# A change to a kernel

A Trainium2 kernel in raw Bass. Each change is traced through the code before it is run; then its result is given, and at the end why.

## The inputs

From the reference program:

~~~python
D_MODEL = 1024
BATCH = 1
SEQ = 512
DEPTH = 2
CHUNK = 64
N_MIXERS = 2
HEAD_DIM_GDN = 128
N_HEADS_GDN = D_MODEL // HEAD_DIM_GDN
GDN_DIM = N_HEADS_GDN * HEAD_DIM_GDN
CONV_K = 4
HEAD_DIM_FOX = 64
N_HEADS_FOX = D_MODEL // HEAD_DIM_FOX
FOX_DIM = N_HEADS_FOX * HEAD_DIM_FOX
Q_BLOCK = 128
N_GROUPS = 4
EXPERTS_PER_GROUP = 8
TOP_K = 2
D_EXPERT = D_MODEL // 4
EPS = 1e-6
kernel_name = 'hybrid_gdn_fox_hmoe_adaln'
_drawn_inputs = setup_inputs
def setup_inputs(seed: int = 0) -> dict:
    key = jax.random.key(seed)
    ks = jax.random.split(key, 24)
    nrm = lambda k, shape, s: jax.random.normal(k, shape, jnp.float32) * s
    n_a = (DEPTH + 1) // N_MIXERS
    n_b = DEPTH // N_MIXERS
    gdn_in = 4 * GDN_DIM + 2 * N_HEADS_GDN
    fox_in = 4 * FOX_DIM + N_HEADS_FOX
    dt = jnp.exp(jax.random.uniform(ks[7], (n_a, N_HEADS_GDN), jnp.float32,
                                    minval=math.log(1e-3), maxval=math.log(1e-1)))
    return {
        'x': nrm(ks[0], (BATCH, SEQ, D_MODEL), 1.0),
        'c': nrm(ks[1], (BATCH, D_MODEL), 1.0),
        'ada_w': nrm(ks[2], (DEPTH, D_MODEL, 6 * D_MODEL), 0.5 * D_MODEL ** -0.5),
        'ada_b': nrm(ks[3], (DEPTH, 6 * D_MODEL), 0.02),
        'gdn_w_in': nrm(ks[4], (n_a, D_MODEL, gdn_in), D_MODEL ** -0.5),
        'gdn_conv': nrm(ks[5], (n_a, CONV_K, 3 * GDN_DIM), CONV_K ** -0.5),
        'gdn_a_log': jnp.log(jax.random.uniform(ks[6], (n_a, N_HEADS_GDN), jnp.float32, minval=1.0, maxval=16.0)),
        'gdn_dt_bias': dt + jnp.log(-jnp.expm1(-dt)),
        'gdn_norm': 1.0 + nrm(ks[8], (n_a, HEAD_DIM_GDN), 0.02),
        'gdn_w_out': nrm(ks[9], (n_a, GDN_DIM, D_MODEL), GDN_DIM ** -0.5),
        'fox_w_in': nrm(ks[10], (n_b, D_MODEL, fox_in), D_MODEL ** -0.5),
        'fox_b_f': 3.0 + nrm(ks[11], (n_b, N_HEADS_FOX), 0.5),
        'fox_q_norm': 1.0 + nrm(ks[12], (n_b, HEAD_DIM_FOX), 0.02),
        'fox_k_norm': 1.0 + nrm(ks[13], (n_b, HEAD_DIM_FOX), 0.02),
        'fox_w_out': nrm(ks[14], (n_b, FOX_DIM, D_MODEL), FOX_DIM ** -0.5),
        'moe_w_group': nrm(ks[15], (DEPTH, D_MODEL, N_GROUPS), D_MODEL ** -0.5),
        'moe_b_group': nrm(ks[16], (DEPTH, N_GROUPS), 0.01),
        'moe_w_router': nrm(ks[17], (DEPTH, D_MODEL, N_GROUPS * EXPERTS_PER_GROUP), D_MODEL ** -0.5),
        'moe_b_router': nrm(ks[18], (DEPTH, N_GROUPS * EXPERTS_PER_GROUP), 0.01),
        'moe_w_gate_up': nrm(ks[19], (DEPTH, N_GROUPS, EXPERTS_PER_GROUP, D_MODEL, 2 * D_EXPERT), D_MODEL ** -0.5),
        'moe_w_down': nrm(ks[20], (DEPTH, N_GROUPS, EXPERTS_PER_GROUP, D_EXPERT, D_MODEL), D_EXPERT ** -0.5),
        'final_norm': 1.0 + nrm(ks[21], (D_MODEL,), 0.02),
    }
def setup_inputs(seed=0):
    import zlib
    import numpy as np
    out = dict(_drawn_inputs(seed))
    spreads = {}
    factors = {'gdn_norm': 6.449,
     'fox_b_f': 21.624,
     'fox_q_norm': 33.433,
     'fox_k_norm': 30.823,
     'moe_b_group': 30.096,
     'moe_b_router': 26.563,
     'final_norm': 7.515}
    for name, (base, spread) in spreads.items():
        noise = np.random.default_rng([zlib.crc32(name.encode()), seed]).standard_normal(out[name].shape)
        drawn = base * np.exp(spread * noise) if base else spread * noise
        out[name] = __import__('jax').numpy.asarray(drawn.astype(out[name].dtype))
    for name, factor in factors.items():
        out[name] = (out[name] * factor).astype(out[name].dtype)
    return out
~~~

## The kernel

This version passes the check below. Parts that the changes do not touch are left out, as marked.

~~~python
from contextlib import ExitStack
import numpy as np
import concourse.bass as bass
from concourse import mybir
F32 = mybir.dt.float32
F32R = mybir.dt.float32r
I32 = mybir.dt.int32
ALU = mybir.AluOpType
ACT = mybir.ActivationFunctionType
AX_X = mybir.AxisListType.X
P = 128
T, D = 512, 1024
NT, KD = T // P, D // P
H = 8
NG, EPG = 4, 8
NE = NG * EPG
DE = 256
CONV = 4
LEVELS = 7
# ... lines 20 to 27 left out
MIX_W = 16 * H // 2 + 16
C = 64
# ... lines 30 to 56 left out
ITEMS, RANK_AT, BASE, CAP = expert_plan()
NI, NP = len(ITEMS), len(RANK_AT)
ENDS = [max(s for s in range(NI) if p in ITEMS[s]) for p in range(NP)]
NO_ROW = 8192
GDN, FOX = 0, 1
def ds(i, n):
    return bass.ds(i, n)
class Link:
    def __init__(self, eng, sem, passed=None):
        self.eng, self.sem, self.base, self.k, self.passed = eng, sem, 0, 0, passed
# ... lines 67 to 83 left out
def build(nc, x, rows, ada_w, ada_b, gdn_w, gdn_ab, gdn_a_log, gdn_dt_bias, gdn_w_out,
          fox_w, fox_f, fox_b_f, fox_w_out, moe_rout_w, moe_rout_b, moe_w_gate_up, moe_w_down, final_norm, out):
    ctx = ExitStack()
    with ctx:
# ... lines 88 to 93 left out
        def sem(name):
            return ctx.enter_context(nc.semaphore(name))
        def sems(name, n):
            return [sem(f"{name}{i}") for i in range(n)]
        ada_rows = nc.dram_tensor("ada_rows", (12, 4, ADA_W), F32, kind="Internal").ap()
        ada_row = lambda i: ada_rows[i:i + 1].rearrange("a j c -> a (j c)")
# ... lines 100 to 104 left out
        X = sb("X", [P, NT, D])
        hT_at = sb_next()
        hT = sb("hT", [P, KD, T])
        wr_at = sb_next()
        Wr = sb("Wr", [P, 4, KD, 512])
# ... lines 110 to 113 left out
        Dr = sb("Dr", [P, 2, 2048])
        shift_scale = sb("shift_scale", [P, 2, D])
        shiftB, scaleB = shift_scale[:, 0, :], shift_scale[:, 1, :]
        gateB = sb("gateB", [P, D])
        ident = sb("ident", [P, P])
        ones = sb("ones", [P, P])
        upto = sb("upto", [P, P])
        before = sb("before", [P, P])
        halves = sb("halves", [P, P])
        negmask = sb("negmask", [P, LEVELS, P])
# ... lines 124 to 134 left out
        fW = sb("fW", [P, KD, 2 * H])
# ... lines 136 to 143 left out
        modc = sb("modc", [P, 2, KD])
        ss = sb("ss", [P, NT])
        rstd = sb("rstd", [P, NT])
# ... lines 147 to 150 left out
        AR = 33 * 512
        arena = sb("arena", [P, AR])
# ... lines 153 to 171 left out
        hrow = [cv(D) for _ in range(2)]
# ... lines 173 to 190 left out
        S = cv(P)
# ... lines 192 to 214 left out
        xgT = [cv(4, P) for _ in range(2)]
        sg = [cv(P) for _ in range(2)]
        ac = [cv(P) for _ in range(2)]
        acT = [cv(P) for _ in range(2)]
        yo = [cv(512) for _ in range(2)]
# ... lines 220 to 231 left out
        gm, gz, gp, m1, m2, e21, w1, w2 = (cv(NT) for _ in range(8))
# ... lines 233 to 255 left out
        nextra = cv(1, dt=I32)
        sidx = cv(4, 1, dt=I32)
# ... lines 258 to 265 stand in the diff
        small_in, small2_in = sem("small_in"), sem("small2_in")
        x_in = sem("x_in")
# ... lines 268 to 271 left out
        dve_link, act_link, pool_link = sem("dve_link"), sem("act_link"), sem("pool_link")
# ... lines 273 to 276 left out
        h_mod, ab_ps = sem("h_mod"), sem("ab_ps")
        ada_ps, ada_rowok = sem("ada_ps"), sem("ada_rowok")
        ada_out = sems("ada_out", 2)
        bc_in = sem("bc_in")
        gate_in = sem("gate_in")
        mix_w = sems("mix_w", 2)
# ... lines 283 to 286 left out
        n_rs, n_h, n_tr, n_ta, n_tb = sem("n_rs"), sem("n_h"), sem("n_tr"), sem("n_ta"), sem("n_tb")
# ... lines 288 to 294 left out
        decay_ps, decay_act, decay_dve = sem("decay_ps"), sem("decay_act"), sem("decay_dve")
# ... lines 296 to 299 left out
        v_ps, k_ps, kq_ps = sem("v_ps"), sem("k_ps"), sem("kq_ps")
        vb_ok, kd_ok, at_ok, qkt_ok, xt_ok = sem("vb_ok"), sem("kd_ok"), sem("at_ok"), sem("qkt_ok"), sem("xt_ok")
# ... lines 302 to 308 stand in the diff
        cum_out, cb_in, cbt_ok = sem("cum_out"), sem("cb_in"), sem("cbt_ok")
        sc_ps, sc_ok, pr_ok, pn_ok, pt_ps, pt_ok, pv_ps = (sem(n) for n in ("sc_ps", "sc_ok", "pr_ok", "pn_ok", "pt_ps", "pt_ok", "pv_ps"))
# ... lines 311 to 313 left out
        y_in = ada_first
        slots_ps = sem("slots_ps")
        fin_ok = sem("fin_ok")
        M = {n: sem(f"moe_{n}") for n in ("xt_ps", "xt", "gu_ps", "sg", "ac", "at_ps", "at", "dn_ps", "yo", "cp_g", "cp_s")}
        M["xg"] = sems("moe_xg", 4)
        M["y"] = sems("moe_y", 2)
        M["done"] = sem("moe_done")
        more_free = sem("more_free")
        more_pe, more_dve, more_act = sem("more_pe"), sem("more_dve"), sem("more_act")
        more_cp = sems("more_cp", 2)
        more_xg = [sems(f"more_xg{i}_", 2) for i in range(2)]
        more_up, more_down, more_y = sems("more_up", 2), sems("more_down", 2), sems("more_y", 2)
# ... lines 326 to 329 left out
        def _(sp):
            pairs = [0, 0]
            def load(dst, src, s, slow=False):
                sp.dma_start(dst, src, allow_slow_non_contiguous=slow).then_inc(s, 16)
# ... lines 334 to 337 left out
            def section_loads(w, h, slot, s):
                load(Wr[:, slot].rearrange("p k n -> p (k n)"), w[ds(h, 1)].rearrange("a p n -> p (a n)"), s)
# ... lines 340 to 357 left out
            def expert_load(i, e, slot):
                load(up_rows[slot], moe_w_gate_up[i, ds(e, 1)].rearrange("a p n -> p (a n)"), moe_w[slot])
# ... lines 360 to 381 left out
            def after_projection(layer):
                sp.wait_ge((proj_ps, fpj_ps)[layer], 4 * H)
                out_load((gdn_w_out, fox_w_out)[layer], 1, 1, mix_w[1])
                if layer == 0:
                    load(X[:], x.rearrange("a (n p) d -> p (a n) d", p=P), x_in)
# ... lines 387 to 393 stand in the diff
                out_load(gdn_w_out, 0, 0, mix_w[0])
            ada_loads(0, (0, 1))
# ... lines 396 to 403 left out
            def sublayer_rows(layer):
# ... lines 405 to 407 left out
                if layer == 1:
                    sp.wait_ge(wo_ok, WO)
                for j in range(2):
                    load(modq[:, layer, j, :], ada_row(layer * 6 + 3 + j)[0].rearrange("(k p) -> p k", p=P), modq_in, slow=True)
                load(gateB[:], ada_row(layer * 6 + 2)[0].partition_broadcast(P), gate_in)
                if layer == 0:
                    sp.wait_ge(ot_ok, H)
                else:
# ... lines 416 to 421 stand in the diff
                if i == 0:
                    sp.wait_ge(ada_part, ADA_PER_HEAD * ADA_HEADS)
# ... lines 424 to 439 stand in the diff
                    down_load(i, e, e)
                def expert_at(p):
                    return sp.value_load(order_i[0:1, RANK_AT[p]:RANK_AT[p] + 1], min_val=0, max_val=NE - 1)
                sp.wait_ge(idx_ok, 4 * i + 2)
                for s in range(NI):
                    for p in range(FIRST, NP):
                        if ENDS[p - SLOTS] == s:
                            e = expert_at(p)
                            sp.wait_ge(m["gu_ps"], B + s + 1)
                            expert_load(i, e, p % SLOTS)
                    for p in range(FIRST, NP):
                        if ENDS[p - SLOTS] == s - 1:
# ... lines 452 to 467 stand in the diff
                        up_more(es[u], u)
# ... lines 469 to 472 left out
                with sp.If(n_p > 1):
                    with sp.Fori(1, n_p) as j:
                        es = pair_of(j)
                        for u in range(2):
                            sp.wait_ge(more_pe, so_far(pairs, i, j) * 8 + (3 + u))
                            up_more(es[u], u)
                        for u in range(2):
                            sp.wait_ge(more_pe, so_far(pairs, i, j) * 8 + (6 + 2 * u))
                            down_more(es[u], u)
                with sp.Else():
                    sp.nop()
# ... lines 484 to 489 stand in the diff
                             y_in[n])
            sublayer_rows(0)
            experts(0)
# ... lines 493 to 505 stand in the diff
            def bias_rows(p):
                after(sp, cbt_ok, p * 2)
                load(cbS.rearrange("p a t -> p (a t)"),
                     cum_rows[ds(p * 2, 2), :].rearrange("a t -> (a t)").partition_broadcast(P), cb_in)
# ... lines 510 to 523 left out
            sp.wait_ge(M["dn_ps"], 2 * NI)
# ... lines 525 to 531 left out
        def _(pe):
            pairs = [0, 0]
            mm = nc.tensor.matmul
# ... lines 535 to 540 stand in the diff
                    hT_ready(phase, n - 2)
                for k in range(KD):
                    last = tr(PS[2 + 2 * (n % 2) + k // 4][:, (k % 4) * P:(k % 4) * P + P],
                              hrow[n % 2][:, k * P:k * P + P], ident[:])
                last.then_inc(n_tr, 1)
            def hT_ready(phase, n):
                pe.wait_ge(n_ta, 4 * phase + n + 1)
                pe.wait_ge(n_tb, 4 * phase + n + 1)
            def narrow(phase, tiles, w, width):
                for n in tiles:
                    hT_ready(phase, n)
                    if phase % 2 and n == 0:
                        pe.wait_ge(r_pos, 4 * (phase // 2) + 1)
                    for k in range(KD):
                        last = mm(PS[6][:, n * width:(n + 1) * width], tile(hT[:, k, :], n), w[:, k, :],
                                  start=(k == 0), stop=(k == KD - 1))
                return last
# ... lines 558 to 729 left out
            def step(s, slot):
                delta(s - 1, lambda a, b: project(s, slot, a, b), 1 - slot)
# ... lines 732 to 770 left out
            def experts(i):
# ... lines 772 to 789 left out
                def gate_up_parts(out_bank, rows_t, w):
                    for k in range(KD):
                        at = rows_t[:, k % 4, C * (k // 4):C * (k // 4) + C]
                        for g in range(2):
                            last = mm(out_bank[C * g:C * g + C, 0:DE], at, w[:, k, g * DE:g * DE + DE], start=(k == 0), stop=(k == KD - 1))
                    return last
                def down_parts(out_bank, act_t, w):
                    for k in range(2):
                        for g in range(2):
                            last = mm(out_bank[C * g:C * g + C, :], act_t[:, C * k:C * k + C],
                                      w[:, k * D + g * 512:k * D + g * 512 + 512], start=(k == 0), stop=(k == 1))
                    return last
# ... lines 802 to 866 left out
                pe.wait_ge(m["yo"], B + NI)
                if i == 0:
                    pe.sem_inc(more_pe, 8)
                with pe.If(n_p > 0):
                    with pe.Fori(0, n_p) as j:
                        jj = so_far(pairs, i, j)
                        for u in range(2):
# ... lines 874 to 898 stand in the diff
                for n in range(NT):
                    for a in range(n + 1):
                        last = mm(tile(PS[5], n)[0:w16, :], lf[:, a * w16:(a + 1) * w16], (upto if a == n else ones)[:],
                                  start=(a == 0), stop=(a == n))
                last.then_inc(decay_ps, 1)
            def project_pair(p, slot, a, b):
                for f in range(a, b):
                    m, k = f // KD, f % KD
                    if m == 0:
                        pe.wait_ge(w_lo_pool, p * KD + (2 * KD + k + 1))
                    if m == 0 and isinstance(p, int) and p == 0:
                        pe.wait_ge(h_lo, KD + k + 1)
                    if k == 0:
                        after(pe, fev, p * 4 + (m - 1))
                    last = mm3(PS[m % 2][:], Whi[:, slot * KD + k, m * P:m * P + P], Wlo[:, slot * KD + k, m * P:m * P + P],
                               hHi[:, k, :], hLo[:, k, :], k)
                    if k == KD - 1:
                        last.then_inc(fpj_ps, 1)
            def attend(p, fill):
# ... lines 918 to 936 left out
                for qt in range(NT):
# ... lines 938 to 956 left out
                    for n in range(qt + 1):
                        for a in range(2):
# ... lines 959 to 965 stand in the diff
            def pair_step(s, slot):
                attend(s - 1, lambda a, b: project_pair(s, slot, a, b))
# ... lines 968 to 975 left out
        def _(act):
            pairs = [0, 0]
            A = nc.scalar.activation
            link = Link(act, act_link)
            eps_ap, one_ap = eps_c[:, 0:1], eps_c[:, 1:2]
            def cp(dst, src):
                return nc.scalar.copy(dst, src)
            def log_exp_tables():
                nc.scalar.preload_act_table_set("natural_log_exp_and_others")
            def rsqrt(dst, src, scale, bias, tmp=None):
# ... lines 986 to 995 stand in the diff
            def h_parts(phase):
                act.wait_ge(n_h, 4 * phase + NT)
                if phase:
                    act.wait_ge(x_out, 16 * NT)
                act.wait_ge(n_tb, 4 * phase + NT)
                act.wait_ge(n_ta, 4 * phase + NT)
                for k in range(KD):
                    cp(hHi[:, k, :], hT[:, k, :]).then_inc(h_hi, 1)
            def rstd_tile(phase, n):
                link(A(sq_junk, X[:, n, :], ACT.Square, accum_out=ss[:, n:n + 1]))
# ... lines 1006 to 1030 stand in the diff
            act.wait_ge(small_in, 16 * 4)
            act.wait_ge(cols_ok, 2)
            A(cact[:], cols[:, 96:104], ACT.Silu).then_inc(act_setup, 1)
# ... lines 1034 to 1040 left out
            act.wait_ge(mix_w[0], 16)
            weights_hi(0, range(KD))
            act.wait_ge(n_h, NT)
            for k in range(KD):
                act.wait_ge(h_mod, k + 1)
                cp(hHi[:, k, :], hT[:, k, :]).then_inc(h_hi, 1)
            act.wait_ge(small2_in, 16 * 6)
            link(A(nega[:], nega[:], ACT.Exp))
            nc.scalar.mul(nega[:], nega[:], -1.0).then_inc(act_setup, 1)
# ... lines 1050 to 1064 left out
            def delta(d, s, take, par, w_n=None):
                act.wait_ge(k_ps, d + 1)
                for n in range(NT):
                    ins = A(aT[:, n * P:n * P + P], PS[3][:, n * P:n * P + P], ACT.Square, accum_out=ssk[:, n:n + 1])
# ... lines 1069 to 1126 left out
            def step(s, slot, w_n=None):
                delta(s - 1, s, lambda m: take_product(s, m), (slot + 1) % 2, w_n)
# ... lines 1129 to 1146 left out
            def experts(i):
                m = M
                B = i * NI
# ... lines 1150 to 1152 left out
                A(e21, e21, ACT.Exp).then_inc(r_e, 1)
                def silu(e, u):
                    act.wait_ge(m["gu_ps"], e + (B + 1))
                    if not isinstance(e, int) or e >= 2:
                        act.wait_ge(m["ac"], e + (B - 1))
                    A(sg[u], PS[u][:, 0:P], ACT.Silu).then_inc(m["sg"], 1)
                def act_turned(e, u):
                    act.wait_ge(m["at_ps"], e + (B + 1))
# ... lines 1161 to 1197 stand in the diff
                        for u in range(2):
                            act.wait_ge(more_pe, jj * 8 + (11 + u))
                            A(sg[u], PS[u][:, 0:P], ACT.Silu).then_inc(more_act, 1)
# ... lines 1201 to 1210 stand in the diff
                log_exp_tables()
            experts(0)
# ... lines 1213 to 1216 left out
            A(tf2, tf2, ACT.Ln, bias=one_ap).then_inc(decay_act, 1)
            def take_pair(p, m):
                act.wait_ge(fpj_ps, p * 4 + (m + 1))
                if m < 2:
# ... lines 1221 to 1223 left out
                    ins = cp(qkr[m], PS[m][:])
                elif m == 2:
                    after(act, vt_ps, p)
                    ins = cp(vT, PS[0][:])
                else:
                    after(act, sgt_ok, p)
                    ins = A(eg, PS[1][:], ACT.Exp, scale=-1.0)
# ... lines 1231 to 1282 left out
        def _(dve):
            pairs = [0, 0]
            TT, TS, STT = nc.vector.tensor_tensor, nc.vector.tensor_scalar, nc.vector.scalar_tensor_tensor
# ... lines 1286 to 1295 left out
            TS(negtri[:], upto[:], -1.0, -NEG, ALU.add, ALU.mult)
            for l in range(LEVELS):
                link(TS(xl, xi, l, None, ALU.logical_shift_right))
                link(TS(xf, xl, 1.0, -1.0, ALU.is_equal, ALU.mult))
# ... lines 1300 to 1306 stand in the diff
                if n >= 2:
                    if phase % 2:
                        dve.wait_ge(hr_out[n % 2], 16 * (2 * (phase // 2) + n // 2))
                    else:
                        dve.wait_ge(n_tr, 4 * phase + n - 1)
                link(STT(out=hrow[n % 2], in0=X[:, n, :], scalar=rstd[:, n:n + 1], in1=scaleB, op0=ALU.mult, op1=ALU.mult))
# ... lines 1313 to 1318 stand in the diff
                if n >= 2:
                    dve.wait_ge(n_tr, n - 1)
                TS(hrow[n % 2], X[:, n, :], rstd[:, n:n + 1], None, ALU.mult).then_inc(n_h, 1)
# ... lines 1322 to 1331 left out
            link(TS(of_k(modc[:, 1, :]), made[:, 1], 1.0, None, ALU.add))
            dve.wait_ge(n_ta, NT)
            for k in range(KD):
                TS(hT[:, k, :], hT[:, k, :], modc[:, 1, k:k + 1], modc[:, 0, k:k + 1], ALU.mult, ALU.add).then_inc(h_mod, 1)
# ... lines 1336 to 1343 stand in the diff
            dve.wait_ge(ab_ps, KD)
            dve.wait_ge(small2_in, 16 * 6)
# ... lines 1346 to 1356 left out
            dve.wait_ge(decay_ps, 1)
# ... lines 1358 to 1361 left out
            TS(nbeg, nbeg, -1.0, None, ALU.mult).then_inc(decay_dve, 1)
# ... lines 1363 to 1365 left out
            def conv(s, m, taps_now=range(CONV)):
                src = cin[m % 2]
                for j in taps_now:
# ... lines 1369 to 1373 left out
                    else:
                        ins = STT(out=qkv[m], in0=src[:, j:j + T], scalar=tap, in1=qkv[m], op0=ALU.mult, op1=ALU.add)
# ... lines 1376 to 1379 left out
            def exponents(d):
                dve.wait_ge(gb_ps, d + 1)
                for n in range(NT):
                    cs = slice(n * P, n * P + P)
                    ins = STT(out=dT[:, cs], in0=PS[2][:, cs], scalar=gc[:, ds(d * NT + n, 1)], in1=negtri[:],
# ... lines 1385 to 1394 left out
            def delta(d, s, par, split=True):
# ... lines 1396 to 1402 left out
                for n in range(NT):
                    cs = slice(n * P, n * P + P)
                    ins = STT(out=aT[:, cs], in0=product(n, 1), scalar=bj[:, n:n + 1], in1=dT[:, cs], op0=ALU.mult, op1=ALU.mult)
# ... lines 1406 to 1409 left out
                for n in range(NT):
                    cs = slice(n * P, n * P + P)
                    ins = STT(out=qkT[:, cs], in0=product(n, 0), scalar=rk[:, n:n + 1], in1=dT[:, cs], op0=ALU.mult, op1=ALU.mult)
# ... lines 1413 to 1467 left out
            def out_projection(layer):
                phase = 2 * layer + 1
                dve.wait_ge(modq_in, 32 * (layer + 1))
                link(TS(modq[:, layer, 1, :], modq[:, layer, 1, :], 1.0, None, ALU.add))
                dve.wait_ge(slots_ps, 4 * layer + 1)
                TT(routB[:, layer, :], routB[:, layer, :], PS[3][:, 0:NG + NE], ALU.add)
                for k in range(KD):
# ... lines 1475 to 1481 stand in the diff
                    dve.wait_ge(wo_ps, layer * 2 * NT + u + 1)
                    if u > 0:
                        dve.wait_ge(wo_ok, layer * WO + u)
                    link(TT(ymul, PS[u % 2][:], gateB[:, cs], ALU.mult))
                    TT(X[:, n, cs], X[:, n, cs], ymul, ALU.add).then_inc(wo_ok, 1)
# ... lines 1487 to 1496 left out
            def route(i):
# ... lines 1498 to 1501 left out
                for n in range(NT):
                    ins = STT(out=lg[:, n, :], in0=PS[6][:, n * (NG + NE):(n + 1) * (NG + NE)], scalar=rstd[:, n:n + 1], in1=routB[:, i, :],
# ... lines 1504 to 1642 left out
            def experts(i):
                m = M
                B = i * NI
                def rows(e, u):
                    dve.wait_ge(m["xt_ps"], e + (B + 1))
                    if not isinstance(e, int) or e >= 2:
                        dve.wait_ge(m["gu_ps"], e + (B - 1))
                    cpv(xgT[u].rearrange("p k j -> p (k j)"), PS[2 + u][:]).then_inc(m["xt"], 1)
                def product(e, u):
                    dve.wait_ge(m["sg"], e + (B + 1))
# ... lines 1653 to 1662 stand in the diff
                step(0, 0)
                item_rows()
                step(1, 1)
                place_in(FIRST, NI, 4 * i + 2)
# ... lines 1667 to 1672 stand in the diff
                more_places()
                step(5, 1)
# ... lines 1675 to 1678 left out
                step(7, 3)
                slot_table(4 * i + 4, NI, NI + MORE)
                step(8, 0)
# ... lines 1682 to 1693 stand in the diff
                        for u in range(2):
# ... lines 1695 to 1727 stand in the diff
            out_projection(0)
# ... lines 1729 to 1735 stand in the diff
            link(TS(tf2, tf1, -1.0, None, ALU.mult))
# ... lines 1737 to 1743 stand in the diff
                STT(out=qh, in0=qkr[0], scalar=cols[:, 105:106], in1=sqr[0], op0=ALU.mult, op1=ALU.mult).then_inc(qkh_ok, 1)
                dve.wait_ge(fr_ok, p * 2 + 2)
                STT(out=kh, in0=qkr[1], scalar=cols[:, 106:107], in1=sqr[1], op0=ALU.mult, op1=ALU.mult).then_inc(qkh_ok, 1)
                for qt in range(NT):
                    w = (qt + 1) * P
                    for a in range(2):
# ... lines 1750 to 1754 left out
                        dve.sem_inc(dve_passed, 1)
# ... lines 1756 to 1758 left out
                        TS(nmx[:, u:u + 1], mx[:, u:u + 1], -1.0, None, ALU.mult).then_inc(sc_ok, 1)
# ... lines 1760 to 1780 left out
        def _(pool):
# ... lines 1782 to 1846 left out
            def experts(i):
# ... lines 1848 to 1918 left out
                with pool.If(n_p > 0):
                    with pool.Fori(0, n_p) as j:
                        jj = so_far(pairs, i, j)
                        for u in range(2):
                            pool.wait_ge(more_pe, jj * 8 + (9 + u))
# ... lines 1924 to 1927 left out
                            gather(u, more_xg[i][u])
# ... lines 1929 to 1935 stand in the diff
                            pool.wait_ge(more_y[u], jj * 16 + 16)
                        pool.sem_inc(more_free, 1)
                    for u in range(2):
# ... lines 1939 to 1946 stand in the diff
            for e in range(FIRST):
                g.memset(firsts[:, e:e + 1], float((FIRST - e) * 2 * T * NE))
                g.memset(jump[:, e:e + 1], float(C * (NI - 2 - e)))
            for r in range(NE):
                g.memset(plan[:, 0, r:r + 1], float(BASE[r]))
                ins = g.memset(plan[:, 1, r:r + 1], float(CAP[r]))
            ins.then_inc(consts, 1)
# ... lines 1954 to 1974 left out
def laid_out(a):
# ... lines 1976 to 1978 left out
    rows = np.zeros((P, P), np.float32)
    rows[0:CONV * 24] = a["gdn_conv"].reshape(CONV * 24, P)
    rows[96:104] = a["c"].reshape(KD, P)
    rows[104] = a["gdn_norm"][0]
# ... lines 1983 to 2022 left out
~~~

## The check

Each version is built for the chip and then run in the instruction-level simulator with its race detector on. The run must end, and the outputs must be finite and agree with the reference within bounds. A version can fail by a data race, a semaphore race, a deadlock, NaN or inf, wrong values, a read of memory that it has not written, or a refusal by the build. The simulator fills memory that was never written with NaN and refuses most reads of bytes that still belong to an earlier tile.

## Change 1, to the kernel above

~~~diff
--- before.py
+++ after.py
@@ -258,8 +258,10 @@
         gidx_i = cv(4, 1, dt=I32)
         hT_rows = hT[:].rearrange("p k t -> p (k t)")
         down_w = [Dr[:, 0, :], Dr[:, 1, :], hT_rows[:, 0:2048], hT_rows[:, 2048:4096], shift_scale[:].rearrange("p s d -> p (s d)")]
-        up_rows = [Wr[:, u].rearrange("p k n -> p (k n)") for u in (2, 3, 0, 1)] + [arena[:, 0:KD * T]]
+        up_rows = [arena[:, 0:KD * T] if u is None else Wr[:, u].rearrange("p k n -> p (k n)") for u in (3, 1, None, 0, 2)]
+        more_rows = [arena[:, 0:KD * T], hT_rows]
         up_w = [w.rearrange("p (k n) -> p k n", k=KD) for w in up_rows]
+        gate_halves = gateB[:, 0:512]
         Y = [arena[:, a:a + NT * D].rearrange("p (n d) -> p n d", n=NT) for a in (0, 8 * D)]
         PS = [ctx.enter_context(nc.psum_tensor(f"PS{i}", [P, 512], F32)) for i in range(8)]
         consts = sem("consts")
@@ -302,7 +304,7 @@
         nt_ok, x1_ps, x1_ok, p_ps, p_ok, lv_ps, lv_ok = (sem(n) for n in ("nt_ok", "x1_ps", "x1_ok", "p_ps", "p_ok", "lv_ps", "lv_ok"))
         wt_ps, wt_ok, vn_ps, vn_ok, s_ps, s_ok = (sem(n) for n in ("wt_ps", "wt_ok", "vn_ps", "vn_ok", "s_ps", "s_ok"))
         o_ps, osq_ok, osum_ok, sso_ps, ro_ok, ot_ok = (sem(n) for n in ("o_ps", "osq_ok", "osum_ok", "sso_ps", "ro_ok", "ot_ok"))
-        wo_ps, wo_ok, y1_ok = sem("wo_ps"), sem("wo_ok"), sem("y1_ok")
+        wo_ps, wo_ok, modc_in = sem("wo_ps"), sem("wo_ok"), sem("modc_in")
         fpj_ps, fev = sem("fpj_ps"), sem("fev")
         fs_ps, fr_ok, qkh_ok = sem("fs_ps"), sem("fr_ok"), sem("qkh_ok")
         vt_ps, vs_ok, sgt_ok = sem("vt_ps"), sem("vs_ok"), sem("sgt_ok")
@@ -387,7 +389,7 @@
                 else:
                     sp.wait_ge(x_out, 16 * NT)
                     load(X[:], x_rows.rearrange("(n p) d -> p n d", p=P), x_in)
-                for e in range(2):
+                for e in (0, 4):
                     expert_load(layer, e, e)
             def first_out_load():
                 sp.wait_ge(proj_ps, 4 * 7)
@@ -416,6 +418,9 @@
                     sp.wait_ge(n_h, 12)
                 load(shiftB, ada_row(layer * 6 + 3)[0].partition_broadcast(P), bc_in)
                 load(scaleB, ada_row(layer * 6 + 4)[0].partition_broadcast(P), bc_in)
+                if layer == 0:
+                    for j in range(2):
+                        load(modc[:, j, :], ada_row(6 + j)[0].rearrange("(k p) -> p k", p=P), modc_in, slow=True)
             def experts(i):
                 m = M
                 B = i * NI
@@ -424,16 +429,17 @@
                 for e in range(2):
                     down_load(i, e, e)
                 sp.wait_ge(wo_ps, i * 2 * NT + NT)
-                expert_load(i, 2, 2)
+                expert_load(i, 3, 3)
                 for n in range(NT):
                     sp.wait_ge(n_h, 4 * (2 * i + 1) + n + 1)
                     load(h_rows[i][n * P:n * P + P, :], hrow[n % 2], hr_out[n % 2])
                     if n == 1:
                         sp.wait_ge(wo_ps, (i + 1) * 2 * NT)
-                        expert_load(i, 3, 3)
-                        expert_load(i, 4, 4)
+                        expert_load(i, 1, 1)
+                        expert_load(i, 2, 2)
                 sp.wait_ge(wo_ok, i * WO + 2 * NT)
-                load(gateB[:], ada_row(i * 6 + 5)[0].partition_broadcast(P), gate_in)
+                for g in range(2):
+                    load(gate_halves[C * g:C * g + C, :], ada_row(i * 6 + 5)[0, 512 * g:512 * g + 512].partition_broadcast(C), gate_in)
                 sp.wait_ge(r_ps, i + 1)
                 down_load(i, 4, 4)
                 for e in range(2, 4):
@@ -452,16 +458,20 @@
                             e = expert_at(p)
                             sp.wait_ge(m["dn_ps"], B + s)
                             down_load(i, e, p % SLOTS)
+                if i == 0:
+                    for p in range(2):
+                        sp.wait_ge(m["gu_ps"], max(ENDS[q] for q in ((28, 29), (30, 31))[p]) + 1)
+                        section_loads(fox_w, p, p, mix_w[p])
                 sp.wait_ge(idx_ok, 4 * i + 4)
                 n_p = sp.value_load(nextra[0:1, 0:1], min_val=0, max_val=PAIRS)
                 pairs[i] = n_p
                 def pair_of(j):
                     return [sp.value_load(item_i[0:1, ds(j * 2 + u, 1)], min_val=0, max_val=NE - 1) for u in range(2)]
                 def up_more(e, u):
-                    load(Wr[:, 2 + u].rearrange("p k n -> p (k n)"), moe_w_gate_up[i, ds(e, 1)].rearrange("a p n -> p (a n)"), more_up[u])
+                    load(more_rows[u], moe_w_gate_up[i, ds(e, 1)].rearrange("a p n -> p (a n)"), more_up[u])
                 def down_more(e, u):
-                    load(Wr[:, u, 0:4].rearrange("p k n -> p (k n)"), moe_w_down[i, ds(e, 1)].rearrange("a p n -> p (a n)"), more_down[u])
-                sp.wait_ge(m["gu_ps"], B + NI)
+                    load(Dr[:, u, :], moe_w_down[i, ds(e, 1)].rearrange("a p n -> p (a n)"), more_down[u])
+                sp.wait_ge(m["dn_ps"], B + NI)
                 with sp.If(n_p > 0):
                     es = pair_of(0)
                     for u in range(2):
@@ -484,6 +494,8 @@
                 sp.nop()
             def combine_load(i):
                 sp.wait_ge(M["done"], i + 1)
+                for u in range(2):
+                    sp.wait_ge(M["y"][u], 8 * NI * (i + 1))
                 for n in range(NT):
                     for k in range(2):
                         load(Y[k][:, n, :], y_rows[i][2 * (k * T + n * P):2 * (k * T + n * P + P), :].rearrange("(p h) c -> p (h c)", h=2),
@@ -493,13 +505,8 @@
             def pair_load(p, slot, n):
                 after(sp, fpj_ps, n * 4)
                 section_loads(fox_w, p, slot, mix_w[slot])
-            sp.wait_ge(M["dn_ps"], NI)
-            load(shiftB, ada_row(1 * 6 + 0)[0].partition_broadcast(P), bc_in)
-            load(scaleB, ada_row(1 * 6 + 1)[0].partition_broadcast(P), bc_in)
             sp.wait_ge(more_pe, so_far(pairs, 0, pairs[0]) * 8 + 8)
             combine_load(0)
-            pair_load(0, 0, 0)
-            pair_load(1, 1, 0)
             for n in range(NT):
                 sp.wait_ge(wo_ok, 2 * NT + n + 1)
                 load(x_rows[n * P:n * P + P, :], X[:, n, :], x_out)
@@ -535,6 +542,9 @@
             tr = nc.tensor.transpose
             def tile(ap, n):
                 return ap[:, n * P:n * P + P]
+            def busy(products):
+                for _ in range(products):
+                    mm(PS[7][:], ident[:], negmask[:, 0:4, :].rearrange("p l j -> p (l j)"), start=True, stop=True)
             def norm_transposes(phase, n):
                 pe.wait_ge(n_h, 4 * phase + n + 1)
                 if n >= 2:
@@ -874,25 +884,27 @@
                             pe.wait_ge(more_xg[i][u], j * 16 + 16)
                             turn_rows(xg[u], 2 + u).then_inc(more_pe, 1)
                         for u in range(2):
-                            pe.wait_ge(more_dve, jj * 4 + (u + 1))
+                            pe.wait_ge(more_dve, jj * 6 + (u + 1))
                             pe.wait_ge(more_up[u], jj * 16 + 16)
-                            gate_up_parts(PS[u], xgT[u], Wr[:, 2 + u]).then_inc(more_pe, 1)
+                            gate_up_parts(PS[u], xgT[u], more_rows[u].rearrange("p (k n) -> p k n", k=KD)).then_inc(more_pe, 1)
                         for u in range(2):
-                            pe.wait_ge(more_dve, jj * 4 + (u + 3))
+                            pe.wait_ge(more_dve, jj * 6 + (u + 3))
                             tr(tile(PS[4], 0), ac[u], ident[:]).then_inc(more_pe, 1)
-                            pe.wait_ge(more_act, jj * 6 + (9 + 2 * u))
+                            pe.wait_ge(more_act, jj * 4 + (7 + u))
                             pe.wait_ge(more_down[u], jj * 16 + 16)
-                            down_parts(PS[6 + u], acT[u], Wr[:, u, 0:4].rearrange("p k n -> p (k n)")).then_inc(more_pe, 1)
+                            down_parts(PS[6 + u], acT[u], Dr[:, u, :]).then_inc(more_pe, 1)
                 with pe.Else():
                     pe.nop()
                 pe.nop()
             out_projection(0, mix_w, ot_ok, H)
             experts(0)
+            pe.wait_ge(y_in[0], 32 * 2)
+            busy(3)
             for n in range(NT):
                 norm_transposes(2, n)
-                if n > 0:
-                    narrow(2, [n - 1], fW, 2 * H)
-            narrow(2, [NT - 1], fW, 2 * H).then_inc(decay_ps, 1)
+                if n < NT - 1:
+                    busy(1)
+                    narrow(2, [n], fW, 2 * H)
             def gate_sums():
                 pe.wait_ge(decay_dve, 6)
                 w16 = 2 * H
@@ -959,7 +971,14 @@
                             last = mm(tile(PS[6], qt)[64 * a:64 * a + 64, :], vS[:, n, 64 * a:64 * a + 64], tile(pT[a], n),
                                       start=(n == 0), stop=(n == qt))
                     last.then_inc(pv_ps, 1)
-            project_pair(0, 0, 0, 2 * KD)
+            hT_ready(2, NT - 1)
+            for k in range(KD + 2):
+                if k < KD:
+                    mm(PS[6][:, (NT - 1) * 2 * H:NT * 2 * H], tile(hT[:, k, :], NT - 1), fW[:, k, :],
+                       start=(k == 0), stop=(k == KD - 1)).then_inc(ab_ps, 1)
+                if k >= 2:
+                    project_pair(0, 0, k - 2, k - 1)
+            project_pair(0, 0, KD, 2 * KD)
             gate_sums()
             project_pair(0, 0, 2 * KD, 4 * KD)
             pe.wait_ge(decay_dve, 7)
@@ -986,10 +1005,6 @@
                 tmp = dst if tmp is None else tmp
                 link(A(tmp, src, ACT.Ln, bias=eps_ap[0:dst.shape[0]], scale=scale))
                 return A(dst, tmp, ACT.Exp, bias=bias, scale=-0.5)
-            def scaled_rows(phase, n):
-                i = phase // 2 - 1
-                act.wait_ge(y_in[n], 32 * (i + 2))
-                nc.scalar.mul(Y[0][:, n, :], Y[0][:, n, :], w1[:, n:n + 1]).then_inc(y1_ok, 1)
             def weights_hi(slot, pieces):
                 for k in pieces:
                     cp(Whi[:, slot * KD + k, :], Wr[:, slot, k, :]).then_inc(w_hi, 1)
@@ -1006,25 +1021,25 @@
                 rsqrt(rstd[:, n:n + 1], ss[:, n:n + 1], 1.0 / D, 0.0, ss[:, n:n + 1]).then_inc(n_rs, 1)
             def norm(phase):
                 for n in range(NT):
-                    if phase in (2, 4):
-                        if n == 0:
-                            scaled_rows(phase, 0)
-                        if n < NT - 1:
-                            scaled_rows(phase, n + 1)
                     act.wait_ge(wo_ok, (phase - 1) // 2 * WO + (NT if phase % 2 else 2 * NT) + n + 1)
                     if phase % 2 and n == NT - 1:
                         take_tile(phase, n - 1)
                     rstd_tile(phase, n)
-                    if phase == 2 and n > 0:
-                        if n == 1:
-                            act.wait_ge(mix_w[0], MIX_W + 16)
-                        weights_hi(0, range(3 * n - 3, min(3 * n, KD)))
+                    if phase == 2:
+                        act.wait_ge(n_rs, 4 * phase + n + 1)
+                        nc.scalar.mul(hrow[n % 2], X[:, n, :], rstd[:, n:n + 1]).then_inc(n_h, 1)
                     if 0 < n and phase < 4 and not (phase % 2 and n == NT - 1):
                         take_tile(phase, n - 1)
                 if phase < 4:
                     take_tile(phase, NT - 1)
             def take_tile(phase, n):
                 act.wait_ge(n_tr, 4 * phase + n + 1)
+                if phase == 2:
+                    for k in range(4):
+                        ins = A(hT[:, k, n * P:n * P + P], PS[2 + 2 * (n % 2)][:, k * P:k * P + P], ACT.Identity,
+                                bias=modc[:, 0, k:k + 1], scale=modc[:, 1, k:k + 1])
+                    ins.then_inc(n_ta, 1)
+                    return
                 cp(hT[:, 0:4, n * P:n * P + P], PS[2 + 2 * (n % 2)][:].rearrange("p (k j) -> p k j", k=4)).then_inc(n_ta, 1)
             nc.scalar.preload_act_table(ACT.Silu)
             act.wait_ge(consts, 4)
@@ -1161,37 +1176,28 @@
                     if not isinstance(e, int) or e >= 2:
                         act.wait_ge(m["dn_ps"], e + (B - 1))
                     cp(acT[u], PS[4][:, 0:P]).then_inc(m["at"], 1)
-                def result(e, u, y_n):
-                    act.wait_ge(m["dn_ps"], e + (B + 1))
-                    if y_n is not None:
-                        act.wait_ge(m["y"][u], y_n + 8 * B)
-                    cp(yo[u], PS[6 + u][:]).then_inc(m["yo"], 1)
-                def step(e, q, y_n):
+                def step(e, q):
                     silu(e, q % 2)
                     if not isinstance(e, int) or e >= 1:
                         act_turned(e - 1, (q + 1) % 2)
-                        result(e - 1, (q + 1) % 2, y_n)
-                def y_free(e):
-                    n = (e - 1) // 2
-                    return 16 * n if n > 0 else None
                 for e in range(0, 5):
-                    step(e, e % 4, y_free(e) if e else None)
+                    step(e, e % 4)
                 with act.Fori(0, 7) as j:
                     for q in range(4):
                         e0 = 5 + q
-                        step(j * 4 + e0, e0 % 4, (j * 2 + (e0 - 1) // 2) * 16)
+                        step(j * 4 + e0, e0 % 4)
                 for e in range(33, NI):
-                    step(e, e % 4, y_free(e))
+                    step(e, e % 4)
                 act_turned(NI - 1, 1)
-                result(NI - 1, 1, 16 * (NI // 2 - 1))
                 log_exp_tables()
+                if i == 0:
+                    act.wait_ge(mix_w[0], MIX_W + 16)
+                    weights_hi(0, range(KD))
                 act.wait_ge(idx_ok, 4 * i + 4)
                 n_p = act.value_load(nextra[0:1, 0:1], min_val=0, max_val=PAIRS)
                 pairs[i] = n_p
                 if i == 0:
-                    act.sem_inc(more_act, 6)
-                for u in range(2):
-                    act.wait_ge(m["y"][u], 8 * B + 16 * (NI // 2))
+                    act.sem_inc(more_act, 4)
                 with act.If(n_p > 0):
                     with act.Fori(0, n_p) as j:
                         jj = so_far(pairs, i, j)
@@ -1201,10 +1207,6 @@
                         for u in range(2):
                             act.wait_ge(more_pe, jj * 8 + (13 + 2 * u))
                             cp(acT[u], PS[4][:, 0:P]).then_inc(more_act, 1)
-                            act.wait_ge(more_pe, jj * 8 + (14 + 2 * u))
-                            if u == 0:
-                                act.wait_ge(more_free, jj + 1)
-                            cp(yo[u], PS[6 + u][:]).then_inc(more_act, 1)
                 with act.Else():
                     act.nop()
                 act.nop()
@@ -1300,7 +1302,7 @@
                 link(TT(negmask[:, l, :], xf, before[:], ALU.mult))
             dve.wait_ge(cols_ok, 2)
             def scale_one(phase):
-                dve.wait_ge(bc_in, 32 * phase)
+                dve.wait_ge(bc_in, 32 * ((phase + 1) // 2))
                 link(TS(scaleB, scaleB, 1.0, None, ALU.add))
             def h_tile(phase, n):
                 dve.wait_ge(n_rs, 4 * phase + n + 1)
@@ -1313,6 +1315,12 @@
                 TT(hrow[n % 2], hrow[n % 2], shiftB, ALU.add).then_inc(n_h, 1)
             def take_tile(phase, n):
                 dve.wait_ge(n_tr, 4 * phase + n + 1)
+                if phase == 2:
+                    for k in range(4):
+                        ins = TS(hT[:, 4 + k, n * P:n * P + P], PS[3 + 2 * (n % 2)][:, k * P:k * P + P],
+                                 modc[:, 1, 4 + k:5 + k], modc[:, 0, 4 + k:5 + k], ALU.mult, ALU.add)
+                    ins.then_inc(n_tb, 1)
+                    return
                 cpv(hT[:, 4:8, n * P:n * P + P], PS[3 + 2 * (n % 2)][:].rearrange("p (k j) -> p k j", k=4)).then_inc(n_tb, 1)
             for n in range(NT):
                 dve.wait_ge(n_rs, n + 1)
@@ -1336,8 +1344,7 @@
             def h_parts(phase):
                 for k in range(KD):
                     dve.wait_ge(h_hi, phase // 2 * KD + k + 1)
-                    if phase == 0:
-                        dve.wait_ge(ab_ps, k + 1)
+                    dve.wait_ge(ab_ps, phase // 2 * KD + k + 1)
                     TT(hLo[:, k, :], hT[:, k, :], hHi[:, k, :], ALU.subtract).then_inc(h_lo, 1)
             hn = lambda ap: ap.rearrange("p (h n) -> p n h", h=H)
             h_parts(0)
@@ -1475,7 +1482,7 @@
                     ins = TS(routW[:, layer, k, :], routW[:, layer, k, :], modq[:, layer, 1, k:k + 1], None, ALU.mult)
                 ins.then_inc(r_pos, 1)
                 dve.wait_ge(x_in, 16 * (layer + 2))
-                dve.wait_ge(gate_in, 16 * (2 * layer + 1))
+                dve.wait_ge(gate_in, 48 * layer + 16)
                 for u in range(2 * NT):
                     nh, n = u // NT, u % NT
                     cs = slice(nh * 512, nh * 512 + 512)
@@ -1653,10 +1660,20 @@
                     if not isinstance(e, int) or e >= 2:
                         dve.wait_ge(m["at_ps"], e + (B - 1))
                     TT(ac[u], sg[u], PS[u][:, P:2 * P], ALU.mult).then_inc(m["ac"], 1)
-                def step(e, q, more=True):
+                def result(e, u, y_n):
+                    dve.wait_ge(m["dn_ps"], e + (B + 1))
+                    if y_n is not None:
+                        dve.wait_ge(m["y"][u], y_n + 8 * B)
+                    TT(yo[u], PS[6 + u][:], gate_halves, ALU.mult).then_inc(m["yo"], 1)
+                def y_free(e):
+                    return 16 * (e // 2) if e > 1 else None
+                def step(e, q, more=True, y_n=None):
                     product(e, q % 2)
-                    if more and (not isinstance(e, int) or e >= 1):
-                        rows(e + 1, (q + 1) % 2)
+                    if not isinstance(e, int) or e >= 1:
+                        if more:
+                            rows(e + 1, (q + 1) % 2)
+                        result(e - 1, (q + 1) % 2, y_free(e - 1) if isinstance(e, int) else y_n)
+                dve.wait_ge(gate_in, 48 * i + 48)
                 rows(0, 0)
                 plan_of_rows()
                 rows(1, 1)
@@ -1667,6 +1684,7 @@
                 product(2, 0)
                 slot_table(4 * i + 3, FIRST, NI)
                 rows(3, 1)
+                result(1, 1, None)
                 step(3, 3)
                 rows_over()
                 step(4, 0)
@@ -1682,12 +1700,15 @@
                 with dve.Fori(0, 6) as j:
                     for q in range(4):
                         e0 = 9 + q
-                        step(j * 4 + e0, e0 % 4)
+                        step(j * 4 + e0, e0 % 4, y_n=(j * 2 + (e0 - 1) // 2) * 16)
                 for e in range(33, NI):
                     step(e, e % 4, more=(e < NI - 1))
+                result(NI - 1, 1, y_free(NI - 1))
                 dve.wait_ge(idx_ok, 4 * i + 4)
                 n_p = dve.value_load(nextra[0:1, 0:1], min_val=0, max_val=PAIRS)
                 pairs[i] = n_p
+                for u in range(2):
+                    dve.wait_ge(m["y"][u], 8 * B + 16 * (NI // 2))
                 with dve.If(n_p > 0):
                     with dve.Fori(0, n_p) as j:
                         jj = so_far(pairs, i, j)
@@ -1695,33 +1716,33 @@
                             dve.wait_ge(more_pe, jj * 8 + (9 + u))
                             cpv(xgT[u].rearrange("p k j -> p (k j)"), PS[2 + u][:]).then_inc(more_dve, 1)
                         for u in range(2):
-                            dve.wait_ge(more_act, jj * 6 + (7 + u))
+                            dve.wait_ge(more_act, jj * 4 + (5 + u))
                             TT(ac[u], sg[u], PS[u][:, P:2 * P], ALU.mult).then_inc(more_dve, 1)
+                        for u in range(2):
+                            dve.wait_ge(more_pe, jj * 8 + (14 + 2 * u))
+                            if u == 0:
+                                dve.wait_ge(more_free, jj + 1)
+                            TT(yo[u], PS[6 + u][:], gate_halves, ALU.mult).then_inc(more_dve, 1)
                 with dve.Else():
                     dve.nop()
                 dve.nop()
             def combine(i):
                 phase = 2 * i + 2
-                dve.wait_ge(gate_in, 16 * (2 * i + 2))
                 if phase < 4:
-                    scale_one(phase)
+                    dve.wait_ge(modc_in, 32)
+                    link(TS(modc[:, 1, :], modc[:, 1, :], 1.0, None, ALU.add))
                 else:
-                    dve.wait_ge(bc_in, 3 * 32 + 16)
+                    dve.wait_ge(bc_in, 2 * 32 + 16)
                 for n in range(NT):
-                    dve.wait_ge(y1_ok, NT * i + n + 1)
-                    link(STT(out=Y[1][:, n, :], in0=Y[1][:, n, :], scalar=w2[:, n:n + 1], in1=Y[0][:, n, :], op0=ALU.mult, op1=ALU.add))
-                    link(TT(Y[1][:, n, :], Y[1][:, n, :], gateB[:], ALU.mult))
-                    TT(X[:, n, :], X[:, n, :], Y[1][:, n, :], ALU.add).then_inc(wo_ok, 1)
+                    dve.wait_ge(y_in[n], 32 * (i + 2))
+                    link(STT(out=X[:, n, :], in0=Y[0][:, n, :], scalar=w1[:, n:n + 1], in1=X[:, n, :], op0=ALU.mult, op1=ALU.add))
+                    STT(out=X[:, n, :], in0=Y[1][:, n, :], scalar=w2[:, n:n + 1], in1=X[:, n, :], op0=ALU.mult, op1=ALU.add).then_inc(wo_ok, 1)
                     if n > 0:
                         finish_tile(phase, n - 1)
                 finish_tile(phase, NT - 1)
-                if phase < 4:
-                    take_tile(phase, NT - 1)
             def finish_tile(phase, n):
                 if phase < 4:
-                    h_tile(phase, n)
-                    if n > 0:
-                        take_tile(phase, n - 1)
+                    take_tile(phase, n)
                 else:
                     dve.wait_ge(n_rs, 4 * phase + n + 1)
                     STT(out=X[:, n, :], in0=X[:, n, :], scalar=rstd[:, n:n + 1], in1=shiftB, op0=ALU.mult, op1=ALU.mult).then_inc(fin_ok, 1)
@@ -1729,7 +1750,6 @@
             route(0)
             experts(0)
             combine(0)
-            dve.wait_ge(decay_ps, 2)
             h_parts(2)
             link(TT(tf1.rearrange("p (n c) -> p n c", n=NT), PS[6][:, 0:NT * 2 * H].rearrange("p (n c) -> p n c", n=NT),
                     bfb[:].unsqueeze(1).to_broadcast([P, NT, 2 * H]), ALU.add))
@@ -1737,7 +1757,7 @@
             TT(tf2, tf2, tf1, ALU.min).then_inc(decay_dve, 1)
             dve.wait_ge(decay_act, 3)
             STT(out=lf, in0=tf1, scalar=0.0, in1=tf2, op0=ALU.min, op1=ALU.subtract).then_inc(decay_dve, 1)
-            dve.wait_ge(decay_ps, 3)
+            dve.wait_ge(decay_ps, 2)
             TS(cumn[0:2 * H, :], PS[5][0:2 * H, :], -1.0, None, ALU.mult).then_inc(decay_dve, 1)
             def attend(p):
                 dve.wait_ge(fr_ok, p * 2 + 1)
@@ -1929,7 +1949,7 @@
                         for u in range(2):
                             scatter_more(j, u)
                             pool.wait_ge(more_cp[i], j * 4 + (u + 5))
-                            pool.wait_ge(more_act, jj * 6 + (10 + 2 * u))
+                            pool.wait_ge(more_dve, jj * 6 + (5 + u))
                             passed()
                             scatter(u, 2 + u, more_y[u])
                         for u in range(2):
@@ -1939,8 +1959,6 @@
                         pool.wait_ge(more_xg[i][u], n_p * 16 + 16)
                 with pool.Else():
                     pool.nop()
-                for u in range(2):
-                    pool.wait_ge(m["y"][u], 8 * B + 16 * (NI // 2))
                 pool.sem_inc(m["done"], 1)
             g.memset(plan[:, 2, :], 0.0)
             g.memset(firsts[:, FIRST:], 0.0)
~~~

### Trace

1. Diff, hunk by hunk.
 - Buffers: `up_rows` is permuted to Wr3, Wr1, arena, Wr0, Wr2. `more_rows` (arena, hT) and `gate_halves` are new.
 - `y1_ok` is replaced by `modc_in`.
 - SP: first expert loads become 0 and 4, then 3, then 1 and 2. modc is loaded from rows 6 and 7. gateB is loaded in halves. fox sections 0 and 1 load inside experts(0). Extra pairs use `more_rows` and Dr. `combine_load` waits for `M["y"]`. The phase-2 shift/scale loads go.
 - PE: `busy` on PS[7], constants for `more_dve`/`more_act`, interleaved last narrow tile with `ab_ps`.
 - ACT: phase-2 hrow, modulated take_tile, earlier `weights_hi`; `result` and `scaled_rows` go.
 - DVE: `result` with the gate, modulated take_tile, new combine; constants for `bc_in`, `gate_in`, `decay_ps`, `ab_ps`.
 - Pool: waits on `more_dve`; the final `m["y"]` wait goes.

2. Slot permutation. Early loads 0 and 4 fill Wr3 and Wr2, the same pair as before. After `wo_ps, i * 2 * NT + NT` expert 3 takes Wr0, as expert 2 did. At n == 1 experts 1 and 2 take Wr1 and the arena, as 3 and 4 did. Each buffer keeps its release wait, and `up_w` derives from the same list, so the consumer name follows. The slot's semaphore moves with the slot. This closes.

3. Can a fox section overwrite live expert weights? Taking SLOTS as 5 (five entries) and NP as 33, p = 28 is slot 3 = Wr0, 29 is slot 4 = Wr2, 30 is slot 0 = Wr3, 31 is slot 1 = Wr1. Section 0 waits for `gu_ps` beyond the ends of 28 and 29, section 1 beyond 30 and 31. Both targets are released, and `down_more` no longer writes Wr0 or Wr1. The count is right: MIX_W = 16*8/2+16 = 80, so the fox load reaches 96, which is `MIX_W + 16`.

4. Does early `weights_hi` hit memory in use? The declaration of `Whi` is left out. ACT reaches it after `act_turned(NI - 1, 1)`, whose `at_ps` comes from PE after every gate/up product; TensorE matmuls complete in program order, by the Trainium skill's TensorE page. So even an overlay on Wr2/Wr3 would be free, and the pair loop now uses arena, hT and Dr. SP issues section 0 before any pair wait, so ACT's wait ends.

5. Pair buffers. Sizes: an up matrix is 8*512 = 4096 columns, exactly hT's 8*512 and the arena slice; Dr[:, u] is 2048 = 2*1024. `sp.wait_ge(m["dn_ps"], B + NI)` retires the down reads of hT and Dr and all arena gate/up reads. The next pair waits for 3+u and 6+2u of the previous one. Closed.

6. Pair counters, jj = 0. `more_pe` starts at 8: turns 9, 10; gate/up 11, 12; then 13, 14, 15, 16. `more_act` starts at 4: silu 5, 6, acT 7, 8; waits are 5+u and 7+u. `more_dve`: rows 1, 2, products 3, 4, results 5, 6; Pool waits for 5+u. For jj = 1 the strides 8, 4, 6 agree. PE's next write of PS[6+u] is behind `more_dve` 9+u, hence behind results 5 and 6. No cycle: results need 14 and 16, which need only acT.

7. Main-loop `result` on DVE. Step 1 runs product 1, rows 2, result 0; item 2 runs result 1 explicitly; step 3 runs result 2 with y >= 16. For e = 9 at j = 0 the wait is (9-1)//2*16 = 64, four scatters of items 0, 2, 4, 6, as item 8 needs. In the last trip e = 32, j = 5, e0 = 12: (10+5)*16 = 240 = 16*15, and item 31 follows 15 odd scatters. Item NI-1 is drained after the loop.

8. Could result(e-1) on DVE starve PE? It precedes product(e+1). Formerly ACT's result(e-1) preceded silu(e+1), which product(e+1) needs, so the same edge existed there. rows(e+1) still precedes it. result(2) needs scatter 0; DVE has by then run place_in and the 4i+3 slot table. Pool's own order is left out, so this closes as far as the printed lines go.

9. Gate. Layer 0: 16, then two halves to 48; layer 1: 64, then 96. Waits `48 * layer + 16` and `48 * i + 48` are full counts. Partitions 64g to 64g+63 get gate columns 512g onwards, matching `down_parts`, which writes half g at `C * g`. `TT(yo[u], PS[6 + u][:], gate_halves, ...)` has one PSUM and one SBUF input, which is legal. gateB is reloaded for layer 1 only after `wo_ok, WO`.

10. The removed `m["y"]` wait in Pool. SP now waits `8 * NI * (i + 1)` on both semaphores before reading y_rows, equal to 16*(NI//2) per layer. Pair scatters are waited by Pool through `more_y` before `done`. DVE takes the old ACT wait before reusing yo. The DRAM read is covered.

11. modc. SP loads it after `ot_ok, H`, long after phase 0's DVE use. DVE waits `modc_in` 32, adds 1 under `link`, then raises `wo_ok`. ACT reads modc after `wo_ok`, so it sees the sum. Row 6 is shift and row 7 scale, matching indices 0 and 1. Are DRAM rows 6 and 7 written yet? The load moved ahead of the `ada_part` wait in experts(0). That wait stands directly before the down loads into Dr. The old load of rows 6 and 7 shows no row wait between `sublayer_rows(0)` and itself either. The opening lines of `sublayer_rows` are left out, so this stays unproved.

12. Phase 2 on ACT. rstd is fenced by ACT's own `n_rs` wait. n = 2 rewrites hrow[0] after take_tile 0 saw `n_tr` 9; n = 3 after 10. `n_h` reaches 12 before phase 3. ACT's bias and scale are [P,1] pointers, legal, and the Trainium skill's ScalarE page puts cheap functions such as identity in every table set. DVE fills halves 4 to 7 and raises `n_tb`. PE's narrow(n) needs ACT iteration n+1, which needs only `wo_ok` n+1. No cycle.

13. `busy` writes PS[7]. PE first waits `y_in[0]` 64, which follows `done`, which follows `more_dve` results. So no reader of PS[7] is pending. Its inputs are setup constants, 4*128 = 512 columns, one bank.

14. Last narrow tile. Phase 0 leaves `ab_ps` at 8; piece k raises it to 9+k; DVE waits 8+k+1 before writing hLo[k]. This protects hT if hLo shares its bytes. PE asks for h_lo of piece k-2 after issuing piece k, so it does not block itself. Tiles 0 to 2 came earlier in order. tf1 reads PS[6] after `ab_ps` 16. `decay_ps` is now 1 and 2, and DVE waits 2.

15. Combine. X gets w1*Y0 and then, under `link`, w2*Y1; the gate is already in Y. `bc_in`: 32, 64, then 80 for the final norm, as waited. hHi's possible overlay on X is guarded by `n_h` 12 and `x_out`.

16. Weighing. Counts, buffers and data flow close everywhere they are printed. The riskiest access is modc's early read of rows 6 and 7, whose guard can only stand in left-out lines. Were it missing, a DRAM race would come first. For the moved weight conversion, ACT's `at_ps` wait in `act_turned(NI - 1, 1)` closes the danger. No certain fault follows, so the forecast is a pass.

Verdict before the run: it passes the check (chance of passing: 77 in 100).

### Result

The version passed the check. It also gave the right result on a Trainium2 chip.

## Why change 1 passed

A near version failed with a data race:

~~~text
RaceCondition: Single-core race (core 0)
READ(rstd) without proper synchronization with prior op WRITE(rstd) which is Activation instruction #472, but this READ is only synchronized with Activation instructions through #471.
Prior Instruction I-9666 : ACT Activation wait:S[act_link]>=48 out=[dt.float32@rstd_set:[[4, 128], [1, 1]]] in=[dt.float32@ss_set:[[4, 128], [1, 1]], 0, -0.5, 0] func=ActivationFunctionType.Exp  update:S[n_rs]++1
Current Instruction I-9667 : ACT Activation out=[dt.float32@arena_set+4096:[[16896, 128], [1, 1024]]] in=[dt.float32@X_set:[[4096, 128], [1, 1024]], 0, dt.float32@rstd_set:[[4, 128], [1, 1]], 0] func=ActivationFunctionType.Identity  update:S[n_h]++1
~~~

From that version to this one:

~~~diff
--- before.py
+++ after.py
@@ -1027,4 +1027,5 @@
                     rstd_tile(phase, n)
                     if phase == 2:
+                        act.wait_ge(n_rs, 4 * phase + n + 1)
                         nc.scalar.mul(hrow[n % 2], X[:, n, :], rstd[:, n:n + 1]).then_inc(n_h, 1)
                     if 0 < n and phase < 4 and not (phase % 2 and n == NT - 1):
~~~

The riskiest spot is the new phase-2 row scaling on ACT. `rstd_tile` ends with an `Exp` that writes `rstd[:, n:n + 1]` and raises `n_rs`; the next ACT instruction reads that column as its scale in `nc.scalar.mul(hrow[n % 2], X[:, n, :], rstd[:, n:n + 1])`. Before the change DVE scaled these rows, in `h_tile`, behind `dve.wait_ge(n_rs, 4 * phase + n + 1)`. Once the reader moves to ACT, only `act.wait_ge(n_rs, 4 * phase + n + 1)` orders the pair: 9 to 12 for n = 0 to 3.

The near version lacks just that line, and its message names the pair: I-9666 (`Exp`, `update:S[n_rs]++1`) writes rstd, and I-9667 (`Identity`, `update:S[n_h]++1`) reads it, synchronized only through #471 when #472 was needed.

The deciding rule comes from the message: program order on ACT does not order a write and a later read. The Trainium skill's VectorE page agrees; it reports a ScalarE accumulator output read stale as the next instruction's scale. A stale read of this `Exp` result on the chip is likely, but not run. The passing version was right on a chip.

The trace in hindsight. The forecast was right. Step 12 decided it: "rstd is fenced by ACT's own `n_rs` wait".

Step 12 is false in "which needs only `wo_ok` n+1": that iteration also waits for `n_rs`, and `take_tile` waits for `n_tr`, 8 + n + 1.

Step 6 is false in "which need only acT": `down_parts` also waits `more_down[u]`, and the first result waits `more_free`.

Neither turns up a cycle.

Step 13 is too broad in "which follows `more_dve` results": that holds only when extra pairs run. With none, `pe.wait_ge(m["yo"], B + NI)` is what shows that the last reader of PS[7] has finished.

Step 11 rested on the left-out start of `sublayer_rows`; the pass settles for the simulator that rows 6 and 7 are ordered before the `modc` load. Steps 3 (SLOTS and NP), 4 (`Whi`) and 8 (Pool's order) also leaned on unprinted lines.

To carry over. When a read of a freshly written per-partition scalar moves onto the engine that writes it, check that a wait that covers the write, or an explicit drain, stands between the two on this engine, since queue order alone does not cover it.
